# Filler matmuls on the tensor engine inside the MoE expert turn, ahead of the second up-projection's weight wait

A Trainium2 kernel in raw Bass, reviewed for correctness before it was run.

## The reference

~~~python
import math
import jax, jax.numpy as jnp
from jax import lax
import numpy as np
D_MODEL = 1024
BATCH = 1
SEQ = 256
DEPTH = 2
HEAD_DIM = 64
N_HEADS_A = 8
N_HEADS_B = 8
MOBA_BLOCK = 256
MOBA_TOPK = 3
MOBA_QCHUNK = 32
DILATED_PAIRS = ((128, 1), (512, 4), (2048, 16))
BAND_BLOCK = 128
ROPE_THETA = 10000.0
GDN_QK_HEADS = 8
GDN_V_HEADS = 16
GDN_HEAD_DIM = 128
GDN_CONV = 4
GDN_CHUNK = 64
N_EXPERTS = 32
N_GROUPS = 4
EXPERTS_PER_GROUP = N_EXPERTS // N_GROUPS
TOP_K = 2
D_FF_EXPERT = 512
MOE_BLOCK = 256
LN_EPS = 1e-5
NORM_EPS = 1e-6
NEG = -1e30
N_EVEN = (DEPTH + 1) // 2
N_ODD = DEPTH // 2
AB_HEADS = N_HEADS_A + N_HEADS_B
AB_IN = 3 * AB_HEADS * HEAD_DIM
AB_OUT = AB_HEADS * HEAD_DIM
GDN_QK = GDN_QK_HEADS * GDN_HEAD_DIM
GDN_V = GDN_V_HEADS * GDN_HEAD_DIM
GDN_CONV_CH = 2 * GDN_QK + GDN_V
GDN_IN = GDN_CONV_CH + GDN_V + 2 * GDN_V_HEADS
DEEPNORM_ALPHA = (2.0 * DEPTH) ** 0.25
DEEPNORM_BETA = (8.0 * DEPTH) ** -0.25
kernel_name = "moba_dilated_gdn_grouped_moe_deepnorm"
f32 = jnp.float32
def layer_norm(x, g, b):
    xf = x.astype(f32)
    mu = xf.mean(-1, keepdims=True)
    var = jnp.square(xf - mu).mean(-1, keepdims=True)
    return ((xf - mu) * lax.rsqrt(var + LN_EPS) * g.astype(f32) + b.astype(f32)).astype(x.dtype)
def rope_tables(seq_len, dim):
    inv = ROPE_THETA ** (-jnp.arange(0, dim, 2, dtype=f32) / dim)
    ang = jnp.arange(seq_len, dtype=f32)[:, None] * inv[None, :]
    return jnp.cos(ang), jnp.sin(ang)
def apply_rope(x, cos, sin):
    x1, x2 = jnp.split(x.astype(f32), 2, axis=-1)
    return jnp.concatenate([x1 * cos - x2 * sin, x2 * cos + x1 * sin], -1).astype(x.dtype)
def moba_attention(q, k, v):
    bsz, nh, seq, dh = q.shape
    nblk = -(-seq // MOBA_BLOCK)
    s_pad = nblk * MOBA_BLOCK
    pad = ((0, 0), (0, 0), (0, s_pad - seq), (0, 0))
    q, k, v = jnp.pad(q, pad), jnp.pad(k, pad), jnp.pad(v, pad)
    scale = dh ** -0.5
    kblk = k.reshape(bsz, nh, nblk, MOBA_BLOCK, dh)
    vblk = v.reshape(bsz, nh, nblk, MOBA_BLOCK, dh)
    kmean = kblk.astype(f32).mean(3)
    qblk = jnp.arange(s_pad) // MOBA_BLOCK
    gate = jnp.einsum('bhsd,bhnd->bhsn', q.astype(f32), kmean)
    fully_past = jnp.arange(nblk)[None, :] < qblk[:, None]
    gate = jnp.where(fully_past, gate, NEG)
    ksel = min(MOBA_TOPK, nblk)
    _, sel = lax.top_k(gate, ksel)
    valid = sel < qblk[:, None]
    nchunk = s_pad // MOBA_QCHUNK
    bi = jnp.arange(bsz)[:, None, None]
    hi = jnp.arange(nh)[None, :, None]
    n_sel = ksel * MOBA_BLOCK
    def to_chunks(t):
        return jnp.moveaxis(t.reshape(bsz, nh, nchunk, MOBA_QCHUNK, t.shape[-1]), 2, 0)
    def step(args):
        qc, selc, validc, c = args
        q0 = c * MOBA_QCHUNK
        ob = q0 // MOBA_BLOCK
        flat = selc.reshape(bsz, nh, MOBA_QCHUNK * ksel)
        kg = kblk[bi, hi, flat].reshape(bsz, nh, MOBA_QCHUNK, n_sel, dh)
        vg = vblk[bi, hi, flat].reshape(bsz, nh, MOBA_QCHUNK, n_sel, dh)
        s_sel = jnp.einsum('bhqd,bhqkd->bhqk', qc, kg).astype(f32) * scale
        s_sel = jnp.where(jnp.repeat(validc, MOBA_BLOCK, axis=-1), s_sel, NEG)
        kown = lax.dynamic_index_in_dim(kblk, ob, axis=2, keepdims=False)
        vown = lax.dynamic_index_in_dim(vblk, ob, axis=2, keepdims=False)
        s_own = jnp.einsum('bhqd,bhkd->bhqk', qc, kown).astype(f32) * scale
        causal = (ob * MOBA_BLOCK + jnp.arange(MOBA_BLOCK))[None, :] <= (q0 + jnp.arange(MOBA_QCHUNK))[:, None]
        s_own = jnp.where(causal, s_own, NEG)
        p = jax.nn.softmax(jnp.concatenate([s_sel, s_own], -1), axis=-1).astype(v.dtype)
        return (jnp.einsum('bhqk,bhqkd->bhqd', p[..., :n_sel], vg)
                + jnp.einsum('bhqk,bhkd->bhqd', p[..., n_sel:], vown))
    out = lax.map(step, (to_chunks(q), to_chunks(sel), to_chunks(valid), jnp.arange(nchunk)))
    out = jnp.moveaxis(out, 0, 2).reshape(bsz, nh, s_pad, dh)
    return out[:, :, :seq]
def band_attention(q, k, v, reach):
    *lead, seq_len, dh = q.shape
    w = BAND_BLOCK
    n = seq_len // w
    qb = q.reshape(*lead, n, w, dh)
    kb = k.reshape(*lead, n, w, dh)
    vb = v.reshape(*lead, n, w, dh)
    def with_prev(t):
        prev = jnp.concatenate([jnp.zeros_like(t[..., :1, :, :]), t[..., :-1, :, :]], axis=-3)
        return jnp.concatenate([prev, t], axis=-2)
    kc, vc = with_prev(kb), with_prev(vb)
    s = jnp.einsum('...nqd,...nkd->...nqk', qb, kc).astype(f32) * dh ** -0.5
    dist = (w + jnp.arange(w))[:, None] - jnp.arange(2 * w)[None, :]
    allowed = (dist >= 0) & (dist <= reach)
    first = (jnp.arange(n) == 0)[:, None, None] & (jnp.arange(2 * w) < w)[None, None, :]
    s = jnp.where(allowed[None] & ~first, s, NEG)
    m = s.max(-1, keepdims=True)
    e = jnp.exp(s - m)
    l = e.sum(-1, keepdims=True)
    o = jnp.einsum('...nqk,...nkd->...nqd', (e / l).astype(v.dtype), vc)
    lse = (m + jnp.log(l))[..., 0]
    return o.reshape(*lead, seq_len, dh), lse.reshape(*lead, seq_len)
def to_strided(t, dil, padded_len):
    bsz, nh, seq, dh = t.shape
    t = jnp.swapaxes(t.reshape(bsz, nh, seq // dil, dil, dh), 2, 3)
    return jnp.pad(t, ((0, 0), (0, 0), (0, 0), (0, padded_len - seq // dil), (0, 0)))
def dilated_attention(q, k, v):
    bsz, nh, seq, dh = q.shape
    outs, lses = [], []
    for window, dil in DILATED_PAIRS:
        sub_len = seq // dil
        padded_len = -(-sub_len // BAND_BLOCK) * BAND_BLOCK
        o, lse = band_attention(to_strided(q, dil, padded_len), to_strided(k, dil, padded_len),
                                to_strided(v, dil, padded_len), window // dil)
        outs.append(jnp.swapaxes(o[..., :sub_len, :], 2, 3).reshape(bsz, nh, seq, dh))
        lses.append(jnp.swapaxes(lse[..., :sub_len], 2, 3).reshape(bsz, nh, seq))
    wts = jax.nn.softmax(jnp.stack(lses), axis=0)
    return jnp.einsum('gbhs,gbhsd->bhsd', wts.astype(q.dtype), jnp.stack(outs))
def attention_mixer(x, w_in, w_out, cos, sin):
    bsz, seq, _ = x.shape
    h = (x @ w_in).reshape(bsz, seq, 3, AB_HEADS, HEAD_DIM)
    h = jnp.moveaxis(h, 1, 3)
    q = apply_rope(h[:, 0], cos, sin)
    k = apply_rope(h[:, 1], cos, sin)
    v = h[:, 2]
    o_a = moba_attention(q[:, :N_HEADS_A], k[:, :N_HEADS_A], v[:, :N_HEADS_A])
    o_b = dilated_attention(q[:, N_HEADS_A:], k[:, N_HEADS_A:], v[:, N_HEADS_A:])
    o = jnp.concatenate([o_a, o_b], axis=1)
    return jnp.swapaxes(o, 1, 2).reshape(bsz, seq, AB_OUT) @ w_out
def causal_dwconv(x, w):
    width = w.shape[0]
    return lax.conv_general_dilated(x, w[:, None, :].astype(x.dtype), window_strides=(1,),
                                    padding=[(width - 1, 0)], dimension_numbers=('NWC', 'WIO', 'NWC'),
                                    feature_group_count=x.shape[-1])
def l2norm(t):
    return t * lax.rsqrt(jnp.sum(t * t, -1, keepdims=True) + NORM_EPS)
def gated_delta_rule(q, k, v, g, beta):
    bsz, nh, seq, dk = q.shape
    dv = v.shape[-1]
    c = GDN_CHUNK
    n = seq // c
    q = q * dk ** -0.5
    q, k, v = (t.reshape(bsz, nh, n, c, t.shape[-1]) for t in (q, k, v))
    beta = beta.reshape(bsz, nh, n, c)[..., None]
    gc = jnp.cumsum(g.reshape(bsz, nh, n, c), axis=-1)
    ii = jnp.arange(c)
    lower = ii[:, None] >= ii[None, :]
    strict = ii[:, None] > ii[None, :]
    diff = gc[..., :, None] - gc[..., None, :]
    decay = jnp.where(lower, jnp.exp(jnp.where(lower, diff, 0.0)), 0.0)
    kb = k * beta
    l_mat = jnp.where(strict, jnp.einsum('...ik,...jk->...ij', kb, k) * decay, 0.0)
    a_mat = l_mat + jnp.eye(c, dtype=f32)
    rhs = jnp.concatenate([v * beta, kb * jnp.exp(gc)[..., None]], -1)
    sol = lax.linalg.triangular_solve(a_mat, rhs, left_side=True, lower=True, unit_diagonal=True)
    u, w = sol[..., :dv], sol[..., dv:]
    attn = jnp.einsum('...ik,...jk->...ij', q, k) * decay
    q_dec = q * jnp.exp(gc)[..., None]
    k_dec = k * jnp.exp(gc[..., -1:] - gc)[..., None]
    chunk_decay = jnp.exp(gc[..., -1])
    def step(state, xs):
        u_i, w_i, q_i, k_i, a_i, d_i = xs
        v_new = u_i - jnp.einsum('bhck,bhkv->bhcv', w_i, state)
        o_i = jnp.einsum('bhck,bhkv->bhcv', q_i, state) + jnp.einsum('bhcj,bhjv->bhcv', a_i, v_new)
        state = state * d_i[..., None, None] + jnp.einsum('bhck,bhcv->bhkv', k_i, v_new)
        return state, o_i
    xs = tuple(jnp.moveaxis(t, 2, 0) for t in (u, w, q_dec, k_dec, attn, chunk_decay))
    _, o = lax.scan(step, jnp.zeros((bsz, nh, dk, dv), f32), xs)
    return jnp.moveaxis(o, 0, 2).reshape(bsz, nh, seq, dv)
def gdn_mixer(x, w_in, conv_w, a_log, dt_bias, norm_g, w_out):
    bsz, seq, _ = x.shape
    h = x @ w_in
    qkv, z, b, a = jnp.split(h, [GDN_CONV_CH, GDN_CONV_CH + GDN_V, GDN_CONV_CH + GDN_V + GDN_V_HEADS], axis=-1)
    qkv = jax.nn.silu(causal_dwconv(qkv, conv_w))
    q, k, v = jnp.split(qkv, [GDN_QK, 2 * GDN_QK], axis=-1)
    rep = GDN_V_HEADS // GDN_QK_HEADS
    def heads(t, n):
        return jnp.swapaxes(t.astype(f32).reshape(bsz, seq, n, GDN_HEAD_DIM), 1, 2)
    q = jnp.repeat(l2norm(heads(q, GDN_QK_HEADS)), rep, axis=1)
    k = jnp.repeat(l2norm(heads(k, GDN_QK_HEADS)), rep, axis=1)
    v = heads(v, GDN_V_HEADS)
    beta = jnp.swapaxes(jax.nn.sigmoid(b.astype(f32)), 1, 2)
    g = -jnp.exp(a_log.astype(f32)) * jax.nn.softplus(a.astype(f32) + dt_bias.astype(f32))
    g = jnp.swapaxes(g, 1, 2)
    o = jnp.swapaxes(gated_delta_rule(q, k, v, g, beta), 1, 2)
    zf = z.astype(f32).reshape(bsz, seq, GDN_V_HEADS, GDN_HEAD_DIM)
    o = o * lax.rsqrt(jnp.mean(o * o, -1, keepdims=True) + NORM_EPS) * norm_g.astype(f32) * jax.nn.silu(zf)
    return o.reshape(bsz, seq, GDN_V).astype(x.dtype) @ w_out
def moe_ffn(x, router_w, router_bias, w1, w3, w2):
    bsz, seq, d = x.shape
    n_tok = bsz * seq
    xf = x.reshape(n_tok, d)
    scores = jax.nn.sigmoid(xf.astype(f32) @ router_w.astype(f32))
    sel = (scores + router_bias.astype(f32)).reshape(n_tok, N_GROUPS, EXPERTS_PER_GROUP)
    group_score = lax.top_k(sel, TOP_K)[0].sum(-1)
    grp = jnp.argmax(group_score, axis=-1)
    in_grp = jnp.take_along_axis(sel, grp[:, None, None], axis=1)[:, 0]
    _, local = lax.top_k(in_grp, TOP_K)
    expert = grp[:, None] * EXPERTS_PER_GROUP + local
    gate = jnp.take_along_axis(scores, expert, axis=1)
    gate = gate / gate.sum(-1, keepdims=True)
    n_asg = n_tok * TOP_K
    e_flat = expert.reshape(-1)
    tok_flat = jnp.repeat(jnp.arange(n_tok, dtype=jnp.int32), TOP_K)
    g_flat = gate.reshape(-1)
    order = jnp.argsort(e_flat)
    e_sorted = e_flat[order]
    counts = jnp.zeros((N_EXPERTS,), jnp.int32).at[e_flat].add(1)
    padded = (counts + MOE_BLOCK - 1) // MOE_BLOCK * MOE_BLOCK
    pad_end = jnp.cumsum(padded)
    pad_start = pad_end - padded
    cnt_start = jnp.cumsum(counts) - counts
    dest = pad_start[e_sorted] + jnp.arange(n_asg) - cnt_start[e_sorted]
    n_blocks = -(-n_asg // MOE_BLOCK) + N_EXPERTS
    cap = n_blocks * MOE_BLOCK
    slot_tok = jnp.full((cap,), n_tok, jnp.int32).at[dest].set(tok_flat[order])
    slot_gate = jnp.zeros((cap,), f32).at[dest].set(g_flat[order])
    block_expert = jnp.minimum(jnp.searchsorted(pad_end, jnp.arange(n_blocks) * MOE_BLOCK, side='right'),
                               N_EXPERTS - 1)
    x_pad = jnp.concatenate([xf, jnp.zeros((1, d), xf.dtype)], axis=0)
    xs = x_pad[slot_tok].reshape(n_blocks, MOE_BLOCK, d)
    def expert_block(args):
        xb, e = args
        hb = jax.nn.silu(xb @ w1[e]) * (xb @ w3[e])
        return hb @ w2[e]
    ys = lax.map(expert_block, (xs, block_expert)).reshape(cap, d)
    out = jnp.zeros((n_tok + 1, d), f32).at[slot_tok].add(ys.astype(f32) * slot_gate[:, None])
    return out[:n_tok].reshape(bsz, seq, d).astype(x.dtype)
def setup_inputs(seed: int = 0) -> dict:
    key = jax.random.key(seed)
    ks = jax.random.split(key, 20)
    def nrm(k, shape, scale):
        return jax.random.normal(k, shape, f32) * scale
    beta = DEEPNORM_BETA
    dt = jnp.exp(jax.random.uniform(ks[6], (N_ODD, GDN_V_HEADS), f32, math.log(1e-3), math.log(1e-1)))
    return {
        "x": nrm(ks[0], (BATCH, SEQ, D_MODEL), 1.0),
        "ab_w_in": nrm(ks[1], (N_EVEN, D_MODEL, AB_IN), D_MODEL ** -0.5),
        "ab_w_out": nrm(ks[2], (N_EVEN, AB_OUT, D_MODEL), beta * AB_OUT ** -0.5),
        "gdn_w_in": nrm(ks[3], (N_ODD, D_MODEL, GDN_IN), D_MODEL ** -0.5),
        "gdn_conv_w": nrm(ks[4], (N_ODD, GDN_CONV, GDN_CONV_CH), GDN_CONV ** -0.5),
        "gdn_a_log": jnp.log(jax.random.uniform(ks[5], (N_ODD, GDN_V_HEADS), f32, 1.0, 16.0)),
        "gdn_dt_bias": dt + jnp.log(-jnp.expm1(-dt)),
        "gdn_norm_g": 1.0 + nrm(ks[7], (N_ODD, GDN_HEAD_DIM), 0.02),
        "gdn_w_out": nrm(ks[8], (N_ODD, GDN_V, D_MODEL), beta * GDN_V ** -0.5),
        "mix_ln_g": 1.0 + nrm(ks[9], (DEPTH, D_MODEL), 0.02),
        "mix_ln_b": nrm(ks[10], (DEPTH, D_MODEL), 0.02),
        "router_w": nrm(ks[11], (D_MODEL, N_EXPERTS), D_MODEL ** -0.5),
        "router_bias": nrm(ks[12], (N_EXPERTS,), 0.01),
        "moe_w1": nrm(ks[13], (DEPTH, N_EXPERTS, D_MODEL, D_FF_EXPERT), D_MODEL ** -0.5),
        "moe_w3": nrm(ks[14], (DEPTH, N_EXPERTS, D_MODEL, D_FF_EXPERT), D_MODEL ** -0.5),
        "moe_w2": nrm(ks[15], (DEPTH, N_EXPERTS, D_FF_EXPERT, D_MODEL), beta * D_FF_EXPERT ** -0.5),
        "ffn_ln_g": 1.0 + nrm(ks[16], (DEPTH, D_MODEL), 0.02),
        "ffn_ln_b": nrm(ks[17], (DEPTH, D_MODEL), 0.02),
    }
def reference(x, ab_w_in, ab_w_out, gdn_w_in, gdn_conv_w, gdn_a_log, gdn_dt_bias, gdn_norm_g, gdn_w_out,
              mix_ln_g, mix_ln_b, router_w, router_bias, moe_w1, moe_w3, moe_w2, ffn_ln_g, ffn_ln_b):
    seq = x.shape[1]
    cos, sin = rope_tables(seq, HEAD_DIM)
    for layer in range(DEPTH):
        j = layer // 2
        if layer % 2 == 0:
            mix = attention_mixer(x, ab_w_in[j], ab_w_out[j], cos, sin)
        else:
            mix = gdn_mixer(x, gdn_w_in[j], gdn_conv_w[j], gdn_a_log[j], gdn_dt_bias[j], gdn_norm_g[j], gdn_w_out[j])
        x = layer_norm(DEEPNORM_ALPHA * x + mix, mix_ln_g[layer], mix_ln_b[layer])
        ffn = moe_ffn(x, router_w, router_bias, moe_w1[layer], moe_w3[layer], moe_w2[layer])
        x = layer_norm(DEEPNORM_ALPHA * x + ffn, ffn_ln_g[layer], ffn_ln_b[layer])
    return x
_drawn_inputs = setup_inputs
def setup_inputs(seed=0):
    import zlib
    import numpy as np
    out = dict(_drawn_inputs(seed))
    spreads = {}
    factors = {'gdn_norm_g': 8.0}
    for name, (base, spread) in spreads.items():
        noise = np.random.default_rng([zlib.crc32(name.encode()), seed]).standard_normal(out[name].shape)
        drawn = base * np.exp(spread * noise) if base else spread * noise
        out[name] = __import__('jax').numpy.asarray(drawn.astype(out[name].dtype))
    for name, factor in factors.items():
        out[name] = (out[name] * factor).astype(out[name].dtype)
    return out
~~~

## The kernel before

This version passed the check below.

Parts that the change does not touch are left out, as marked.

~~~python
from contextlib import ExitStack
import numpy as np
import concourse.bass as bass
from concourse import mybir
F32 = mybir.dt.float32
BF16 = mybir.dt.bfloat16
I32 = mybir.dt.int32
U32 = mybir.dt.uint32
U8 = mybir.dt.uint8
ALU = mybir.AluOpType
ACT = mybir.ActivationFunctionType
AX = mybir.AxisListType.X
P = 128
D = 1024
SEQ = 256
NT = SEQ // P
DJ = D // P
HALF = 512
ALPHA = (2.0 * 2) ** 0.25
LN_EPS = 1e-5
NEG = -1e30
DH = 64
HEADS = 16
PAIRS = HEADS // 2
ATT_SCALE = DH ** -0.5
GH = 8
VH = 16
GD = 128
GDN_EPS = 4e-6
TAPS = 4
QKV_CH = 4096
BLK = 32
INV = VH * NT
GROUPS = VH // 4
G_ROWS = 2 * 32 + VH
SOLVE_BANKS = (2, 3, 6, 7)
O_BANKS = ((4, 5), (6, 7), (0, 1), (2, 3))
EARLY = 5
GDN_COLS = (2, 3, 0, 1, 4, 5, 6, 7, 8, 9, 10, 11)
NE = 32
NG = 4
EG = NE // NG
CAP = 32
TILES = P // CAP
Q = D // TILES
FH = HALF // TILES
PASSES = SEQ // CAP
NIT = PASSES * NE
OWN_HEAD, OWN_MORE, OWN_STEP, OWN_LAST = 9, 20, 7, 2
QK_BANKS = (6, 3)
O_BANK = 7
ATT_OUT = 3
TURNS = 22
# ... lines 54 to 59 left out
RING = 6
SLOTS = 9
DEPTH = SLOTS // 3
GROUP = DEPTH
GDN_OUT = 4
# ... lines 65 to 72 left out
MOE_SLOTS = ((8, 6, 7, 3, 0, 1, 2, 4, 5), (8, 4, 5, 6, 7, 0, 1, 2, 3))
FIRST_LOADS = ((0, 4, 5, 6, 3, 1, 2, 7, 8), tuple(range(SLOTS)))
OWN = 27
HELD = {3 * OWN: SLOTS, 3 * OWN + 1: SLOTS + 2, 3 * OWN + 2: SLOTS + 1}
LN_AT = 3
def turn_of(e):
    return e - (e > OWN)
LN_FREE = 1 + max(e for e in range(NE) if e != OWN and turn_of(e) % DEPTH == LN_AT // 3)
# ... lines 81 to 101 left out
ATT_FILL, GDN_FILL, MOE_BASE = fill_counts()
COLS = {}
_at = 0
for _n, _w in (("ident", P), ("ones", P), ("upper", P), ("mask_a", 384), ("mask_b", 384), ("cos", 64), ("sin", 64),
               ("iota", CAP), ("uincl", P), ("alpha", P), ("stack", NE)):
    COLS[_n] = (_at, _w)
    _at += _w
N_CONST = _at
def tables():
    out = np.zeros((P, N_CONST), np.float32)
    p = np.arange(P)[:, None]
    def put(name, value):
        a, w = COLS[name]
        out[:, a:a + w] = value
    put("ident", p == np.arange(P)[None])
    put("alpha", ALPHA * (p == np.arange(P)[None]))
    put("ones", 1.0)
# ... lines 119 to 143 left out
def build(nc, a, out):
    with ExitStack() as ctx:
        def sb(name, shape, dt=F32):
            return ctx.enter_context(nc.sbuf_tensor(name, shape, dt))
        def sem(name):
            return ctx.enter_context(nc.semaphore(name))
# ... lines 150 to 155 left out
        arena = sb("arena", [P, 72 * 256])
        const = sb("const", [P, N_CONST])
        upper_b = sb("upper_b", [P, P], BF16)
        ones_b = sb("ones_b", [P, P], BF16)
# ... lines 160 to 169 left out
        psum = [ctx.enter_context(nc.psum_tensor(f"bank{i}", [P, HALF], F32)) for i in range(8)]
        def k(name):
            at, w = COLS[name]
            return const[:, at:at + w]
        ident = k("ident")
        def area(kb, shape, dt=F32, size=4):
            n = int(np.prod(shape)) * size // 4
# ... lines 177 to 249 left out
        TT = area(48, [INV, P])
# ... lines 251 to 254 left out
        TR = area(64, [INV, 2 * BLK])
        LA = ring[:, 3:6].rearrange("p s j f -> p (s j f)").rearrange("p (h w x c) -> p h w x c", h=VH, w=2, x=3)
        y_flat = xy[:, NT * D:]
        Lb = y_flat[:, 0:D].rearrange("p (i j) -> p i j", i=BLK)
        X = y_flat[:, D:2 * D].rearrange("p (i j) -> p i j", i=BLK)
        YS = y_flat[:, 0:D].rearrange("p (m j) -> p m j", m=INV)
# ... lines 261 to 285 left out
        wba = k("mask_a")[:, P:3 * P].rearrange("p (j n) -> p j n", j=DJ)
        cw_in = const[:, COLS["cos"][0]:COLS["cos"][0] + P]
        flag = sb("flag", [P, 2, 2], I32)
        ident_in, const_in, small_in, ln_in, gdn_in, out_done = (
# ... lines 290 to 361 left out
        def _(sp):
# ... lines 363 to 402 left out
            def load_more(layer):
# ... lines 404 to 406 left out
                with sp.If(over > CAP):
                    sp.wait_ge(fast[layer].y_ps, NE + fast[layer].e)
                    def load_expert(n, c, again=True):
                        for m, src in enumerate(expert_parts(layer, n % NE)):
                            if again:
# ... lines 412 to 421 left out
                with sp.Else():
                    sp.nop()
            sp.dma_start(ident, a["const"][:, 0:P]).then_inc(ident_in, 16)
            for t in range(NT):
                sp.dma_start(x[:, t], a["x"][0, t * P:(t + 1) * P, :]).then_inc(x_half[t], 16)
            src = rows(a["ab_w_in"][0], slice(0, HALF))
            for i in range(2):
                sp.dma_start(ring[:, slot_att(0), 4 * i:4 * i + 4], src[:, 4 * i:4 * i + 4]).then_inc(first_in[i], 16)
            sp.dma_start(const[:, P:], a["const"][:, P:]).then_inc(const_in, 16)
            for g in range(2):
                for w in range(3):
# ... lines 433 to 448 left out
                else:
                    sp.wait_ge(mix_ps, 4)
            load_experts(0, free_for_moe0, early)
            load_more(0)
            for u in range(12):
                if u < 3:
                    e, m = divmod(LN_AT + 1 + u, 3)
                    sp.wait_ge((fast[0].w1_used, fast[0].h_ps, fast[0].y_ps)[m], LN_FREE + e - LN_AT // 3)
                elif u < 11:
                    sp.wait_ge(cv_ps, 2 * (u - 3) + 2)
                else:
                    sp.wait_ge(z_ps, 2)
                col = GDN_COLS[u] * HALF
                load_gdn(u, rows(a["gdn_w_in"][0], slice(col, col + HALF)))
                if u == 2:
                    sp.wait_ge(fast[0].w1_used, OWN + 1)
                    load_unit(1, 3 * OWN)
            for g in range(2):
                for h in range(2):
                    u = 12 + 2 * g + h
                    if u < 15:
                        sp.wait_ge(z_ps, 2 * (u - 12) + 4)
                    else:
                        sp.wait_ge(s3_ps, GROUPS)
                        load_unit(1, 0)
                        sp.wait_ge(og_ps, 2 * GROUPS)
                    load_gdn(u, tiles(a["gdn_w_out"][0][g * D:(g + 1) * D], slice(h * HALF, (h + 1) * HALF)))
            def free_for_moe1(u):
                if u < 3:
                    sp.wait_ge(og_ps, 2 * GROUPS)
                elif u < 5:
                    sp.wait_ge(gt_ps, 2 * GROUPS)
                elif u < 7:
                    sp.wait_ge(mid_ps, u - 4)
                else:
                    sp.wait_ge(mix_ps, 12)
            load_experts(1, free_for_moe1, (0,))
            load_more(1)
            for t in range(NT):
                sp.wait_ge(x_ready, 7 + t)
                sp.dma_start(out[0, t * P:(t + 1) * P, :], x[:, t]).then_inc(out_done, 16)
            sp.wait_ge(out_done, 16 * NT)
        @block.gpsimd
        def _(pool):
            def load_ln(n, g, b):
                dst = lnp[n]
                pool.dma_start(dst[:, 0], g.partition_broadcast(P)).then_inc(ln_in, 16)
                pool.dma_start(dst[:, 1], b.partition_broadcast(P)).then_inc(ln_in, 16)
            nc.gpsimd.memset(head_one[:, 0:1], 0.0)
            nc.gpsimd.memset(head_one[:, 1:2], 1.0)
            nc.gpsimd.memset(head_one[:, 2:], 0.0)
            nc.gpsimd.memset(flag[:], 0).then_inc(init, 1)
            nc.gpsimd.memset(eps[:, 0:1], GDN_EPS)
            nc.gpsimd.memset(eps[:, 1:2], 1.5).then_inc(init, 1)
            pool.wait_ge(proj_ps, 1)
            pool.dma_start(rw[:], a["router_w"].rearrange("(c p) e -> p c e", p=P)).then_inc(small_in, 16)
            pool.dma_start(rbias[:], a["router_bias"].partition_broadcast(P)).then_inc(small_in, 16)
            pool.wait_ge(s_ps, HEADS)
            load_ln(0, a["mix_ln_g"][0], a["mix_ln_b"][0])
            pool.wait_ge(fast[0].h_ps, NE)
            pool.dma_start(cw_in, a["gdn_conv_w"][0].rearrange("w (c p) -> (w c) p", p=P)).then_inc(gdn_in, 16)
            nc.gpsimd.memset(ba_add[:, 0:VH], 0.0).then_inc(init, 1)
            src = a["gdn_w_in"][0][:, QKV_CH + 2048:QKV_CH + 2080]
            pool.dma_start(wba, src.rearrange("(p j) n -> p j n", j=DJ)).then_inc(gdn_in, 16)
            pool.dma_start(ba_add[:, VH:2 * VH], a["gdn_dt_bias"][0].partition_broadcast(P)).then_inc(gdn_in, 16)
            pool.dma_start(a_log, a["gdn_a_log"][0].partition_broadcast(P)).then_inc(gdn_in, 16)
            pool.dma_start(g_norm, a["gdn_norm_g"].rearrange("o d -> d o")).then_inc(gdn_in, 16)
            pool.wait_ge(x_ready, 4)
            for n in range(2):
                nc.gpsimd.memset(xc[:, n, :, 0:TAPS - 1], 0.0).then_inc(init, 1)
            nc.gpsimd.memset(X, 0.0).then_inc(init, 1)
            pool.wait_ge(init, 6)
            nc.gpsimd.memset(y_flat[:, D:2 * D:BLK + 1], 1.0).then_inc(init, 1)
            nc.gpsimd.memset(TT, 0.0).then_inc(init, 1)
            pool.wait_ge(vt_ps, GH)
            nc.gpsimd.memset(TR[0:BLK, :, BLK:2 * BLK], 0.0).then_inc(init, 1)
            pool.wait_ge(gt_ps, 2 * GROUPS)
            load_ln(2, a["mix_ln_g"][1], a["mix_ln_b"][1])
        @block.tensor
        def _(pe):
            mm, transpose = nc.tensor.matmul, nc.tensor.transpose
            def att_ready(u):
                pe.wait_ge(slot_full[slot_att(u)], 16 * ATT_FILL[u])
            def gdn_ready(u):
                pe.wait_ge(slot_full[slot_gdn(u)], 16 * GDN_FILL[u])
            def transpose_x(n, t):
                if n == 0:
                    pe.wait_ge(x_half[t], 16)
                elif n % 2 and t:
                    pe.wait_ge(x_first, n // 2 + 1)
                else:
                    pe.wait_ge(x_ready, 2 * (n - 1) + 1 + t)
                    if n == 2 and t:
                        pe.wait_ge(y_sb, 2 * n)
                for j in range(DJ):
                    if n % 2 and t and j == DJ // 2:
                        pe.wait_ge(x_ready, 2 * n)
                    of = x[:, t, j * P:(j + 1) * P] if n % 2 else x[:, t, j::DJ]
                    last = transpose(psum[xT_bank(n, 2 * t + j // 4)][:, j % 4 * P:(j % 4 + 1) * P], of, ident)
                    if j % 4 == 3:
                        last.then_inc(xT_ps, 1)
            def xT_ready(n, j):
                pe.wait_ge(xT_sb, 3 * n + 3)
                if j >= 4:
                    pe.wait_ge(xT_last, n + 1)
            def attention():
                pe.wait_ge(ident_in, 16)
                for t in range(NT):
                    transpose_x(0, t)
                order = [(0, 0), (0, 1), (0, 2), (1, 0), (1, 1), (1, 2)]
                qk = [n for n in range(6) if order[n][1] < 2]
                def project(n, t, js=range(DJ)):
                    if js[0] == 0:
                        if n:
                            att_ready(n)
                            if order[n - 1][1] < 2:
                                pe.wait_ge(rope_sb, 2 * qk.index(n - 1) + t + 1)
                            else:
                                pe.wait_ge(v_sb, 2 * (n // 3 - 1) + t + 1)
                    for j in js:
                        if n == 0:
                            xT_ready(0, j)
                            pe.wait_ge(first_in[j // 4], 16)
                        last = mm(psum[4 + t][:], xT[:, j, t * P:(t + 1) * P], ring[:, slot_att(n), j],
                                  start=(j == 0), stop=(j == DJ - 1))
                    if js[-1] == DJ - 1:
                        last.then_inc(proj_ps, 1)
                def transpose_qk(n, t):
                    i = qk.index(n)
                    pe.wait_ge(rope_sb, 2 * i + t + 1)
                    if i:
                        pe.wait_ge(qkT_sb, 2 * (i - 1) + t + 1)
                    for q in range(4):
                        last = transpose(psum[QK_BANKS[t]][:, q * P:(q + 1) * P], qk_tok[:, t, q * P:(q + 1) * P], ident)
                    last.then_inc(tr_ps, 1)
                def scores(pair):
                    if pair % 4 == 0:
                        pe.wait_ge(qkT_sb, 4 * (pair // 4 + 1))
                    if pair:
                        pe.wait_ge(s_read, 2 * pair)
                    for t in range(NT):
                        for e in range(2):
                            part = slice(e * DH, (e + 1) * DH)
                            last = mm(psum[e][:, t * P:(1 + 2 * t) * P], qkT[part, 0, pair, t * P:(t + 1) * P],
                                      qkT[part, 1, pair, 0:(t + 1) * P], start=True, stop=True)
                            if t:
                                last.then_inc(s_ps, 1)
                def transpose_p(h):
                    pe.wait_ge(p_sb, h + 1)
                    if h:
                        pe.wait_ge(pT_sb, h)
                    for q in range(3):
                        last = transpose(psum[2][:, q * P:(q + 1) * P], s_sb[:, h % 4, q * P:(q + 1) * P], ident)
                    last.then_inc(pT_ps, 1)
                def values(pair):
                    pe.wait_ge(pT_sb, 2 * pair + 2)
                    if pair % 4 == 0:
                        pe.wait_ge(v_sb, 2 * (pair // 4 + 1))
                    if pair:
                        pe.wait_ge(oT_sb, pair)
                    for t in range(NT):
                        for e in range(2):
                            h = 2 * pair + e
                            last = mm(psum[O_BANK][e * DH:(e + 1) * DH, t * P:SEQ], vtk[:, t, h * DH:(h + 1) * DH],
                                      pT[:, e, 2 * t * P:(2 + t) * P], start=(t == 0), stop=(t == 1))
                            if t:
                                last.then_inc(o_ps, 1)
                def output(t, h, cs):
                    for c in cs:
                        last = mm(psum[ATT_OUT + 2 * h + t][:], oT[:, c, t * P:(t + 1) * P], ring[:, slot_att(6 + h), c],
                                  start=(c == 0), stop=(c == PAIRS - 1))
# ... lines 620 to 634 left out
                        transpose_p(head_at(s - 3))
                    if s < 12:
                        project(3 + s // 4, s // 2 % 2, range(4 * (s % 2), 4 * (s % 2) + 4))
                    elif s < 20:
                        if s == 14:
                            pe.wait_ge(v_sb, 4)
                        if s == 12:
                            pe.wait_ge(qkT_sb, 8)
                            pe.wait_ge(oT_sb, PAIRS // 2)
                            for h in range(2):
                                att_ready(6 + h)
                        i = s - 12
                        output(i // 4, i // 2 % 2, range(2 * (i % 2), 2 * (i % 2) + 2))
                pe.wait_ge(oT_sb, PAIRS)
                for t in range(NT):
                    for h in range(2):
                        output(t, h, range(PAIRS // 2, PAIRS)).then_inc(mix_ps, 1)
            def router(layer):
                pe.wait_ge(small_in, 32)
                n = 1 + 2 * layer
                for t in range(NT):
                    transpose_x(n, t)
                    if t == 0:
                        pe.wait_ge(xT_sb, 3 * n + 2)
                        pe.wait_ge(y_sb, 2 * n)
                    for j in range(DJ):
                        if t:
                            xT_ready(n, j)
                        q = j % TILES
                        last = mm(psum[5 + 2 * t][q * NE:(q + 1) * NE, 0:P], rw[:, j], xT[:, j, t * P:(t + 1) * P],
                                  start=(j < TILES), stop=(j >= TILES), tile_position=(0, q * NE))
                    last.then_inc(lgT_ps, 1)
                for t in range(NT):
                    pe.wait_ge(lgT_sb, NT * layer + t + 1)
                    last = mm(psum[6][:, t * NE:(t + 1) * NE], lgT[:, t], k("stack"), start=True, stop=True)
                last.then_inc(lg_ps, 1)
                def residual(h):
                    mm(psum[h][:], k("alpha"), x[:, :, h * Q:(h + 1) * Q], start=True, stop=False)
                for h in range(3):
                    residual(h)
                pe.wait_ge(a_sb, layer + 1)
                r = psum[6]
                mm(r[:, 0:NE], upper_b[:], both_b[:, 0], start=True, stop=True)
                mm(r[:, NE:2 * NE], ones_b[:], both_b[:, 0], start=True, stop=False)
                mm(r[:, NE:2 * NE], upper_b[:], both_b[:, 1], start=False, stop=True)
                mm(r[:, 2 * NE:3 * NE], ones_b[:], both_b[:, 0], start=True, stop=False)
                mm(r[:, 2 * NE:3 * NE], ones_b[:], both_b[:, 1], start=False, stop=True).then_inc(rank_ps, 1)
                residual(3)
            def gather(s, b, wait):
                pe.wait_ge(s.pick, wait + s.e)
                for t in range(NT):
                    by_j = x[:, t].rearrange("p (q j) -> p j q", j=DJ)
                    for h in range(TILES):
                        last = mm(psum[4][h * CAP:(h + 1) * CAP, 0:Q].rearrange("p (c q) -> p c q", c=2), pick[:, b, t],
                           by_j[:, h::TILES], start=(t == 0), stop=(t == NT - 1), tile_position=(0, h * CAP))
                last.then_inc(s.gathered, 1)
                pe.wait_ge(s.gpick, wait + s.e)
                for t in range(NT):
                    last = transpose(psum[5][:, t * P:(t + 1) * P],
                                     gpick[:, b, t].rearrange("p d s -> p (d s)"), ident)
                last.then_inc(s.gpT_ps, 1)
            def turn_tokens(s, wait):
                pe.wait_ge(s.xe, wait)
                for c in range(2):
                    last = transpose(psum[4][:, Q + c * P:Q + (c + 1) * P], xe[:, c], ident)
                last.then_inc(s.hT_ps, 1)
            def scatter(s, b, wait, stop=False):
                pe.wait_ge(s.y, wait + s.g)
                pe.wait_ge(s.gpt, wait + s.g)
                for t in range(NT):
                    for h in range(TILES):
                        part = slice(h * CAP, (h + 1) * CAP)
                        last = mm(psum[h][:, t * Q:(t + 1) * Q], gpT[part, b, t], y_e[part], start=False, stop=stop and t == NT - 1,
                                  skip_group_check=not (stop and t == NT - 1), tile_position=(h * CAP, 0))
                return last
            def experts(s, steps, slot_of, full, whole):
                def turn(i, cs, ends):
                    for c in cs:
                        n, b = i * GROUP + c, c % GROUP
                        ends_here = ends and c == cs[-1]
                        slots = [slot_of(3 * (n if ends else c) + m) for m in range(3)]
                        filled = [full(i, c, m) for m in range(3)]
                        pe.wait_ge(s.xe, i * (2 * GROUP) + (2 * c + 2 + 2 * s.e))
                        pe.wait_ge(s.gpt, n + (2 + s.g))
                        for m in range(2):
                            pe.wait_ge(*filled[m])
                            for j in range(DJ):
                                for h in range(TILES):
                                    last = mm(psum[5][h * CAP:(h + 1) * CAP, m * FH:(m + 1) * FH], xeT[:, j],
                                              slot_tile(slots[m])[:, j, h // 2 * SEQ + h % 2:(h // 2 + 1) * SEQ:2],
                                              start=(j == 0), stop=(j == DJ - 1), tile_position=(0, h * CAP))
                            last.then_inc((s.w1_used, s.h_ps)[m], 1)
                        scatter(s, (b - 1) % GROUP, n + 1)
                        pe.wait_ge(s.hm, n + (1 + s.e))
                        transpose(psum[6][:, 0:P], hm, ident).then_inc(s.hT_ps, 1)
                        if not ends_here:
                            gather(s, (b + 1) % GROUP, n + 2)
                        pe.wait_ge(s.hT, n + (1 + s.e))
                        pe.wait_ge(*filled[2])
                        w2 = w2_view(slots[2])
                        for g in range(TILES):
                            for h in range(TILES):
                                last = mm(psum[7][h * CAP:(h + 1) * CAP, 0:Q], hT[:, g],
                                          w2[:, g // 2, g % 2, h * Q:(h + 1) * Q],
                                          start=(g == 0), stop=(g == TILES - 1), tile_position=(0, h * CAP))
                        last.then_inc(s.y_ps, 1)
                        if not ends_here:
                            turn_tokens(s, i * (2 * GROUP) + (2 * c + 3 + 2 * s.e))
                gather(s, 0, 1)
                turn_tokens(s, 1 + 2 * s.e)
                with pe.Fori(0, whole) as i:
                    turn(i, range(GROUP), False)
                turn(whole, range(steps - whole * GROUP), True)
                scatter(s, (steps - 1) % GROUP, steps + 1, True).then_inc(s.scattered, 1)
            def moe(layer):
                router(layer)
                def full(i, c, m):
                    if isinstance(i, int):
                        u = 3 * (i * GROUP + c) + m
                        slot = slot_moe(layer, u)
                        before = 0 if u in HELD else turn_of(u // 3) // DEPTH
                        return slot_full[slot], 16 * (MOE_BASE[layer][slot] + 1 + before)
                    slot = slot_moe(layer, 3 * c + m)
                    return slot_full[slot], i * 16 + 16 * (MOE_BASE[layer][slot] + 1)
                def more_ready(i, c, m):
                    each = 16 if m == 2 else 32
                    return more_full[layer][2 * c + m // 2], i * each + each
                experts(fast[layer], NE, lambda u: slot_moe(layer, u), full, OWN // GROUP)
                pe.wait_ge(flag_sb, layer + 1)
                over = pe.value_load(flag[0:1, layer, 0:1])
                with pe.If(over > CAP):
                    pe.wait_ge(more[layer].y, 1 + more[layer].g)
                    for h in range(TILES):
                        mm(psum[h][:], ident, y[:, :, h * Q:(h + 1) * Q], start=True, stop=False)
                    experts(more[layer], NIT - NE, lambda u: slot_more(layer, u), more_ready, (NIT - NE - 1) // GROUP)
                with pe.Else():
                    pe.nop()
                pe.sem_inc(mix_ps, 4)
            def conv_weights():
                pe.wait_ge(gdn_in, 80)
                transpose(psum[7][:, 0:P], cw_in, ident).then_inc(cw_ps, 1)
            def gdn():
                transpose_x(2, 0)
                conv_weights()
                transpose_x(2, 1)
                def gate_columns():
                    xT_ready(2, DJ - 1)
                    for j in range(DJ):
                        q = j % TILES
                        last = mm(psum[6][q * 32:(q + 1) * 32, 0:SEQ], wba[:, j], xT[:, j],
                                  start=(j < TILES), stop=(j >= TILES), tile_position=(0, q * 32))
                    last.then_inc(ba_ps, 1)
                def gate_tokens():
                    pe.wait_ge(ba_sb, 1)
                    for t in range(NT):
                        last = mm(psum[5][:, t * 32:(t + 1) * 32], ba_T[:, t * P:(t + 1) * P], k("stack"),
                                  start=True, stop=True)
                    last.then_inc(bt_ps, 1)
                def decay_sums():
                    pe.wait_ge(g_sb, 1)
                    col, row = psum[5][:, 64:96], psum[4][0:VH, 0:SEQ]
                    mm(col[:, 0:VH], k("uincl"), decay[:, 0], start=True, stop=True)
                    mm(col[:, VH:], k("ones"), decay[:, 0], start=True, stop=False)
                    mm(col[:, VH:], k("uincl"), decay[:, 1], start=False, stop=True)
                    mm(row[:, 0:P], decay[:, 0], k("uincl"), start=True, stop=True)
                    mm(row[:, P:], decay[:, 0], k("ones"), start=True, stop=False)
                    mm(row[:, P:], decay[:, 1], k("uincl"), start=False, stop=True).then_inc(gr_ps, 1)
                def project(n, i):
                    if i == 0:
                        if n >= 2:
                            pe.wait_ge(xc_sb, 3 * (n - 1))
# ... lines 806 to 822 left out
                def turn_norms(w):
                    pe.wait_ge(nr_sb, w + 1)
                    for t in range(NT):
                        last = transpose(psum[2 + w][:, SEQ + t * P:SEQ + (t + 1) * P], norm_rows[w][:, t * P:(t + 1) * P], ident)
                    last.then_inc(nr_ps, 1)
                def decay_rows(hk):
# ... lines 829 to 833 left out
                    for e in range(2):
                        h = 2 * hk + e
                        bank = psum[6 + e][:, 0:384]
                        mm(bank, head_bf[0:G_ROWS, h:h + 1].to_broadcast([G_ROWS, P]),
                           g_row[0:G_ROWS].rearrange("p x c -> p (x c)"), start=True, stop=False)
                        last = mm(bank.rearrange("p (x c) -> p x c", x=3)[:, 0:3:2], mask_bf[:], ident_bf[:],
                                  start=False, stop=True)
                    last.then_inc(row_ps, 1)
                def products(w, hk):
# ... lines 843 to 848 left out
                    if hk == 0:
                        pe.wait_ge(si_sb, 4 * (w + 1))
                    bank = psum[4 + hk % 2]
                    mm(bank[:, 0:SEQ], gq[:, 0, hk, 0:P], gq[:, w, hk], start=True, stop=True)
                    mm(bank[:, SEQ:384], gq[:, 0, hk, P:SEQ], gq[:, w, hk, P:SEQ], start=True, stop=True).then_inc(kk_ps, 1)
                def v_tokens(m):
                    hk = m - 8
# ... lines 856 to 860 left out
                    for t in range(NT):
                        for e in range(2):
                            last = transpose(psum[2 + m % 2][:, (2 * t + e) * P:(2 * t + e + 1) * P],
                                             vT[:, m % 2, e, t * P:(t + 1) * P], ident)
                    last.then_inc(vt_ps, 1)
                def z_block(i):
# ... lines 867 to 913 left out
                for m in range(INV):
                    for q in (0, 2):
                        last = mm(place((2, 3), 16, m, part(q + 1)), low(m, part(q), part(q + 1)), TR[part(q), m, 0:BLK],
                                  start=True, stop=True, tile_position=(q * BLK, (q + 1) * BLK))
                    if m % 16 == 15:
                        last.then_inc(lv_ps, 1)
# ... lines 920 to 922 left out
                for m in range(INV):
                    if m % 16 == 0:
                        pe.wait_ge((lv_act, lv_dve)[m // 16], 2)
                    mm(place((4, 5), 16, m, part(1)), TT[part(1), m, part(1)], YS[part(1), m],
                       start=True, stop=True, tile_position=(BLK, BLK))
                    for q in (1, 3):
                        last = mm(place((4, 5), 16, m, part(q - 1)), YS[part(q), m], TT[part(q), m, part(q)],
                                  start=True, stop=True, tile_position=(q * BLK, (q - 1) * BLK))
                    if m % 16 == 15:
                        last.then_inc(lv_ps, 1)
# ... lines 933 to 935 left out
                for m in range(INV):
                    if m % 16 == 0:
                        pe.wait_ge((lv_act, lv_dve)[m // 16], 3)
                    last = mm(place((6, 7, 2, 3), 8, m, part(2, 2)), low(m, part(0, 2), part(2, 2)), TR[part(0, 2), m],
                              start=True, stop=True, tile_position=(0, 2 * BLK))
                    if m % 8 == 7:
                        last.then_inc(lv_ps, 1)
# ... lines 943 to 945 left out
                for m in range(INV):
                    if m % 16 == 0:
                        pe.wait_ge((lv_act, lv_dve)[m // 16], 7)
                    last = mm(place((4, 5, 6, 7), 8, m, part(0, 2)), YS2[part(2, 2), m], TT[part(2, 2), m, part(2, 2)],
                              start=True, stop=True, tile_position=(2 * BLK, 0))
                    if m % 8 == 7:
                        last.then_inc(lv_ps, 1)
                def solve(g, left, right):
                    for hh in range(4):
                        h = 4 * g + hh
                        last = mm(psum[SOLVE_BANKS[g]][:, hh * P:(hh + 1) * P], left(h), right(h), start=True, stop=True)
                    return last
                def read_out(g, t):
# ... lines 959 to 975 left out
                def gated_transpose(i):
                    g, t = i // 2, i % 2
                    pe.wait_ge(go_sb, 4 * (i + 1))
                    for hh in range(4):
                        last = transpose(psum[O_BANKS[g][t]][:, hh * P:(hh + 1) * P], go[:, 4 * g + hh, t], ident)
                    last.then_inc(gt_ps, 1)
                for i in range(1, 2 * GROUPS):
# ... lines 983 to 1013 left out
        def _(act):
# ... lines 1015 to 1101 left out
            def gdn():
# ... lines 1103 to 1107 left out
                def taps(n):
                    act.wait_ge(cv_ps, n + 1)
                    if n >= 2:
                        act.wait_ge(cv_sb, 2 * (n - 1))
                        act.wait_ge(si_sb, n - 1)
                    bank = psum[n % 2][:].rearrange("p (i t) -> p i t", i=2)
                    copy(xc[:, n % 2, :, TAPS - 1:], bank).then_inc(xc_sb, 1)
                    for i in range(2):
                        at = (TAPS - 1) * 32 + conv_block(n, i)
                        copy(cv[:, n % 2, i], bank[:, i], scale=cw[:, at:at + 1]).then_inc(xc_sb, 1)
                def decays(hk):
                    act.wait_ge(row_ps, hk + 1)
                    for e in range(2):
                        h = 2 * hk + e
                        bank = psum[6 + e][:, 0:384].rearrange("p (x c) -> p x c", x=3)
                        do(LA[:, h, 1, 0:2], bank[:, 0:2], ACT.Exp, bias=col_bias[:, 0, h:h + 1]).then_inc(dt_sb, 1)
                        do(LA[:, h, 1, 2], bank[:, 2], ACT.Exp, bias=col_bias[:, 1, h:h + 1]).then_inc(dt_sb, 1)
                def evacuate_v(hk):
                    act.wait_ge(vt_ps, hk + 1)
# ... lines 1127 to 1185 left out
                def part(q, n=1):
                    return slice(q * BLK, (q + n) * BLK)
                def tile_of(bank, per, rows_):
                    return psum[bank][rows_].rearrange("p (m j) -> p m j", m=per)
                act.wait_ge(lv_ps, 1)
                for q in (1, 3):
# ... lines 1192 to 1247 left out
        def _(dve):
# ... lines 1249 to 1303 left out
            def attention():
# ... lines 1305 to 1327 left out
                for s in range(TURNS):
# ... lines 1329 to 1353 left out
                    if s == 10:
# ... lines 1355 to 1357 left out
                        for x_ in range(2):
                            own(v.tensor_copy(ident_bf[:, x_], ident))
                        own(v.tensor_copy(head_bf[:], k("stack")[:, 0:VH]))
                layer_norm(0)
# ... lines 1362 to 1413 left out
            def experts(layer, s, steps, base):
# ... lines 1415 to 1485 left out
                with dve.Fori(0, whole) as i:
                    turn(i, range(GROUP), False)
                turn(whole, range(steps - whole * GROUP), True)
            def moe(layer):
                route(layer)
# ... lines 1491 to 1500 left out
            def gdn():
# ... lines 1502 to 1544 left out
                def decayed(w, hk):
# ... lines 1546 to 1548 left out
                    two = slice(2 * hk, 2 * hk + 2)
                    bank = psum[4 + hk % 2][:, 0:384].rearrange("p (x c) -> p x c", x=3)
                    v.tensor_tensor(out=LA[:, two, w], in0=bank.unsqueeze(1).to_broadcast([P, 2, 3, P]), in1=LA[:, two, 1],
                                    op=ALU.mult).then_inc(la_sb, 1)
                def z_gated(i):
# ... lines 1554 to 1640 left out
                for q in (0, 2):
                    inverse_out_T(q)
                def tile_of(bank, per, rows_):
                    return psum[bank][rows_].rearrange("p (m j) -> p m j", m=per)
                dve.wait_ge(lv_ps, 2)
                dve.wait_ge(TR_sb, 3)
# ... lines 1647 to 1693 left out
_INPUTS = ("x", "ab_w_in", "ab_w_out", "gdn_w_in", "gdn_conv_w", "gdn_a_log", "gdn_dt_bias", "gdn_norm_g", "gdn_w_out",
           "mix_ln_g", "mix_ln_b", "router_w", "router_bias", "moe_w1", "moe_w3", "moe_w2", "ffn_ln_g", "ffn_ln_b")
def kernel(**inputs):
    import concourse.bacc as bacc
    from concourse.bass_utils import run_bass_kernel_spmd
    nc = bacc.Bacc("TRN2", target_bir_lowering=False, num_devices=1, dynamic_dma_scratch_size=4096)
    const = tables()
    arrays = {name: np.ascontiguousarray(inputs[name]) for name in _INPUTS}
    arrays["const"] = const
    aps = {name: nc.dram_tensor(f"in_{name}", v.shape, mybir.dt.from_np(v.dtype), kind="ExternalInput").ap()
           for name, v in arrays.items()}
    out = nc.dram_tensor("out", (1, SEQ, D), F32, kind="ExternalOutput").ap()
# ... lines 1706 to 1709 left out
~~~

## The change

The expert turn waits on streamed weight slots, and an idle tensor engine falls back to its slower clock. The change adds a helper, `fill_wait`, that issues throwaway identity matmuls over constant columns. It runs eight of them between the `w1` and `w3` products, so the array stays busy while the next slot fills. The results go to the half of bank 7 that the down-projection does not use, and nothing reads them.

~~~diff
--- before.py
+++ after.py
@@ -530,8 +530,11 @@
             def att_ready(u):
                 pe.wait_ge(slot_full[slot_att(u)], 16 * ATT_FILL[u])
             def gdn_ready(u):
                 pe.wait_ge(slot_full[slot_gdn(u)], 16 * GDN_FILL[u])
+            def fill_wait(bank, count, a=0, b=4 * P):
+                for _ in range(count):
+                    mm(bank[:, a:b], ident, const[:, a:b], start=True, stop=True)
             def transpose_x(n, t):
                 if n == 0:
                     pe.wait_ge(x_half[t], 16)
                 elif n % 2 and t:
@@ -716,8 +719,10 @@
                         filled = [full(i, c, m) for m in range(3)]
                         pe.wait_ge(s.xe, i * (2 * GROUP) + (2 * c + 2 + 2 * s.e))
                         pe.wait_ge(s.gpt, n + (2 + s.g))
                         for m in range(2):
+                            if m == 1:
+                                fill_wait(psum[7], 8, Q, 2 * Q)
                             pe.wait_ge(*filled[m])
                             for j in range(DJ):
                                 for h in range(TILES):
                                     last = mm(psum[5][h * CAP:(h + 1) * CAP, m * FH:(m + 1) * FH], xeT[:, j],
~~~

## The check

The check is the build for the chip, then a run in the instruction-level simulator with its race detector on. The run must end, and the outputs must be finite and agree with the reference within bounds. The ways it can end:

A. it passes
B. a data race: two accesses to the same memory (SBUF, PSUM or DRAM) that nothing orders, a PSUM bank conflict among them
C. a semaphore race: a wait that different increments can meet, or an increment or clear that is not ordered with a wait and can change what the wait sees
D. deadlock or hang: instructions wait on each other for ever, whether the build finds the cycle, the simulator stops, or the run times out
E. NaN or inf turns up in an output or on the way
F. wrong values: finite, but they differ from the reference by more than the check allows
G. a read of memory that was never written or still holds another tile's data, or an access out of bounds
H. the build refuses the kernel: no space, an operand or instruction that the hardware rules do not allow, or a check of the builder such as low-precision accumulation
I. the chip stops the program with an error

## The review, before the run

**Shapes and operands, safe.** `Q` is 1024/4 = 256, so `fill_wait(psum[7], 8, Q, 2 * Q)` writes `psum[7][:, 256:512]`. That is 128 partitions by 256 fp32, inside one 2 KiB bank. The moving operand `const[:, 256:512]` is "upper" plus the first 128 columns of "mask_a". Both operands are fp32.

**Constants, safe as far as shown.** `wba` takes `mask_a[:, P:3*P]`, which is const columns 512:768. `cw_in` starts at column 1152. Neither overlaps 256:512. The DMA into `const[:, P:]` is the one that brings in "alpha" and "stack", which PE already reads in the router. Any mask value of -1e30 times 0 or 1 stays finite.

**Written bits, safe.** Each fill has `start=True`, which clears the bits of all of bank 7. The y group in that bank opens with `start=(g == 0)` and closes with `stop=(g == TILES - 1)` inside one turn, after the fills. No group is open across them. The scatter groups that do stay open are in banks 0 to 3. No value that is used changes.

**Semaphores, safe.** The fills carry no `then_inc` and add no wait, so counts and loop offsets stay as they were. No new wait cycle is possible. Eight 256-column fp32 matmuls per expert will not time the run out.

**Bank 7 against its reader: the doubtful place.** In turn n-1, PE writes y into `psum[7][..., 0:Q]` and signals `s.y_ps`. ScalarE or VectorE then evacuates it into `y_e` and raises `s.y`. In the old turn n, the first PE write to bank 7 was the w2 product. That came after `scatter(s, (b - 1) % GROUP, n + 1)`, whose `pe.wait_ge(s.y, wait + s.g)` proves that y of expert n-1 has been read out. The fills now stand before that scatter.

At the fill of turn n, PE has passed these waits:
- `s.xe` at 2n+2, offsets aside: `xeT` for expert n has been copied out.
- `s.gpt` at n+2: the gate transpose of expert n has been copied out. It was produced by `gather` in turn n-1, before the w2 product, so its copy need not come after y's.
- `filled[0]`, which is a weight DMA.
- From turn n-1, `s.y` at n only. That covers expert n-2.

So the `xeT` copy is the likeliest to imply the y read. PE raises `y_ps` and then runs `turn_tokens`, which leads to that copy. The order holds if the same engine evacuates y first and `xeT` second. It fails if the two evacuations are on different engines with no wait between them, or if the critical `xeT` copy goes first.

The engine code is not shown. The semaphores suggest a split: `xe` and `hT` use the `s.e` offset and share `hT_ps`, while `y` and `gpt` use `s.g` and are awaited together in `scatter`. `xeT` is on the critical path, and y is not needed until the late scatter. That favours separate engines, with nothing ordering y's read against the fill.

Using columns `Q:2*Q` keeps the bytes apart but not the bank. The Trainium skill's PSUM page says that a TensorE write and an engine read in the same bank and 32-partition quadrant collide even at disjoint columns. The fills cover all four quadrants.

The first case is n = 1. At n = 0 of layer 0's first `experts` call the earlier users of bank 7 are closed by `lgT_sb` and `oT_sb`. Bank 6 would have been closed: its last reader is the hT evacuation, which PE awaited with `s.hT` in turn n-1. Bank 4 is also closed, by `s.xe` at 2n+2.

**Least trust:** the fill into `psum[7]` ahead of the `s.y` wait. A pass needs the y copy ordered before one of the signals PE has waited for, or a detector that looks only at bytes or at actual overlap in time.

Chances: A 31%, B 62%, C 1%, D 1%, E 1%, F 1%, G 1%, H 1%, I 1%.

Forecast: B

## The result

The version failed with a data race.

~~~text
PsumBankConflict: PSUM bank conflict (core 0): PE WRITE(bank7) and the earlier DVE READ(bank7) both use PSUM bank 7, partitions 0-31, and nothing orders them: the earlier instruction is DVE instruction #209 and engine PE is only synchronized with DVE instructions through #208. Two engines may not access one 2048-byte PSUM bank within the same 32-partition quadrant at the same time, reads included and whether or not their bytes overlap (here partitions 0-127 on DVE and 0-127 on PE): the bank is one single-ported RAM per partition and the hardware does not arbitrate. On trn2 the NEFF runs to completion and NRT reports TRAINIUM_NC_ERROR_TYPE_PSUM_COLLISION (NRT_EXEC_COMPLETED_WITH_ERR, code 1004), a colliding read can return corrupted data and a colliding Activation or DVE write is mostly dropped; measured for every pairing of a PE write, an Activation read or write and a DVE read or write in one block, clean across quadrants and across banks. Order the two with a semaphore wait, or put them on different banks. (neuron-cc's scheduler fences such pairs, in a pass concourse does not run; Tile serializes the accesses to each PSUM bank.)
Prior Instruction I-6725 : DVE TensorCopy wait:S[moe_y_ps]>=R[DVE_tmp_6708] out=[dt.float32@const_set+832:[[1600, 128], [1, 256]]] in=[dt.float32@bank7_set:[[512, 128], [1, 256]]]  update:S[moe_own]++1
Current Instruction I-1207 :  PE Matmult out=[dt.float32@bank7_set+256:[[512, 128], [1, 256]]] in=[dt.float32@const_set+256:[[1600, 128], [1, 256]], dt.float32@const_set:[[1600, 128], [1, 128]]] start_tensor_calc=True stop_tensor_calc=True tile_size=(128, 128) tile_position=(0, 0) 
~~~

## The repair

A later version passed the same check. Against the failing version:

~~~diff
--- before.py
+++ after.py
@@ -525,21 +525,21 @@
             pool.wait_ge(gt_ps, 2 * GROUPS)
             load_ln(2, a["mix_ln_g"][1], a["mix_ln_b"][1])
         @block.tensor
         def _(pe):
             mm, transpose = nc.tensor.matmul, nc.tensor.transpose
             def att_ready(u):
                 pe.wait_ge(slot_full[slot_att(u)], 16 * ATT_FILL[u])
             def gdn_ready(u):
                 pe.wait_ge(slot_full[slot_gdn(u)], 16 * GDN_FILL[u])
-            def fill_wait(bank, count, a=0, b=4 * P):
+            def fill_wait(bank, count):
                 for _ in range(count):
-                    mm(bank[:, a:b], ident, const[:, a:b], start=True, stop=True)
+                    mm(bank[:, 0:3 * P], ident, const[:, 0:3 * P], start=True, stop=True)
             def transpose_x(n, t):
                 if n == 0:
                     pe.wait_ge(x_half[t], 16)
                 elif n % 2 and t:
                     pe.wait_ge(x_first, n // 2 + 1)
                 else:
                     pe.wait_ge(x_ready, 2 * (n - 1) + 1 + t)
                     if n == 2 and t:
                         pe.wait_ge(y_sb, 2 * n)
@@ -715,19 +715,19 @@
                     for c in cs:
                         n, b = i * GROUP + c, c % GROUP
                         ends_here = ends and c == cs[-1]
                         slots = [slot_of(3 * (n if ends else c) + m) for m in range(3)]
                         filled = [full(i, c, m) for m in range(3)]
                         pe.wait_ge(s.xe, i * (2 * GROUP) + (2 * c + 2 + 2 * s.e))
                         pe.wait_ge(s.gpt, n + (2 + s.g))
                         for m in range(2):
                             if m == 1:
-                                fill_wait(psum[7], 8, Q, 2 * Q)
+                                fill_wait(psum[6], 6)
                             pe.wait_ge(*filled[m])
                             for j in range(DJ):
                                 for h in range(TILES):
                                     last = mm(psum[5][h * CAP:(h + 1) * CAP, m * FH:(m + 1) * FH], xeT[:, j],
                                               slot_tile(slots[m])[:, j, h // 2 * SEQ + h % 2:(h // 2 + 1) * SEQ:2],
                                               start=(j == 0), stop=(j == DJ - 1), tile_position=(0, h * CAP))
                             last.then_inc((s.w1_used, s.h_ps)[m], 1)
                         scatter(s, (b - 1) % GROUP, n + 1)
                         pe.wait_ge(s.hm, n + (1 + s.e))
~~~

## Which parts matter

Each of these was run through the same check:

- only the part of the repair at lines 724 to 724 (from `fill_wait(psum[7], 8, Q, 2 * Q)`) of the failing version: passed the check

## Why

**The fault.** The added line `fill_wait(psum[7], 8, Q, 2 * Q)` makes PE write columns 256 to 511 of bank 7 on all 128 partitions. The message shows this write: output at `bank7_set+256`, 256 columns.

The same bank holds the down-projection result in columns 0 to 255. PE writes it at the end of a turn and raises `s.y_ps`. The message names the reader, a DVE TensorCopy that waits on `moe_y_ps` and copies 128 by 256 floats out of bank 7. The byte ranges differ, but the bank and the quadrants are the same, and the checker goes by those.

**Why nothing orders them.** Take turn n in code order. Before the fill, PE passes `pe.wait_ge(s.xe, ...)`, `pe.wait_ge(s.gpt, n + (2 + s.g))` and the first weight slot's wait. The wait that covers the y of expert n-1 is `pe.wait_ge(s.y, wait + s.g)` inside `scatter(s, (b - 1) % GROUP, n + 1)`, which stands after the `for m in range(2)` loop.

The last `s.y` wait that PE passed was in turn n-1, with argument n. The closing call `scatter(s, (steps - 1) % GROUP, steps + 1, True)` shows that argument k covers expert k-2. So at the fill PE knows that expert n-2 has been read out, and not expert n-1.

Before the change, the next PE write to bank 7 was the w2 product. It comes after the scatter, so the scatter's wait protected it. The fill moved the first write of the turn ahead of that wait. The message puts the gap at one instruction: the copy is DVE instruction #209, and PE is synchronized with DVE only through #208.

**The repair.** Its call line becomes `fill_wait(psum[6], 6)`. That line alone, put into the failing version, passed. There the helper still had its defaults `a=0, b=4 * P`, so the fills covered all 512 columns of bank 6.

Bank 6 works because of PE's own code. In the turn it receives `transpose(psum[6][:, 0:P], hm, ident)`, and later in that turn PE waits `pe.wait_ge(s.hT, n + (1 + s.e))` for the result. When the next turn's fill starts, that wait has passed. The turn's own hm transpose overwrites what the fill left in columns 0 to 127, and PE runs its matmuls in program order. The repair therefore cures the race: from the second turn on, the fill has a wait that covers the bank's last reader. In the first turn after the router, bank 6 last held the router's rank sums; their reader is not shown, and the passing run is the evidence there.

**What has nothing to do with it.** The helper's new signature and the narrower `0:3 * P` range are not needed, as the partial run shows. The count going from 8 to 6 is on the line that passed and was not run apart from the bank. By the code, a count adds no ordering, so the bank is what matters. Keeping bank 7 and placing the fills after the scatter should also be ordered (not run), but they would then no longer fill the wait before the second weight slot.

**Not settled.** The message does not give the loop trip. By the code, the first turn that can have an unread y from the same `experts` call is n = 1. What DVE #208 is, and which engine copies `xeT`, is not shown either.

## On a chip

It could do harm: the Trainium skill's PSUM page reports measured collisions between a TensorE write and a VectorE read of one bank and quadrant even at disjoint columns, with wrong data in the read and status 1004. Here that could corrupt the expert output copied into SBUF, but only if the copy and the fills overlap in time. Nothing shown settles how often they would, since the fills come after a whole `w1` product.

## The review in hindsight

The review forecast B and named the fault the tool reported. The deciding step was to list the waits PE had passed at the fill and to find "`s.y` at n only. That covers expert n-2", while the wait for expert n-1 still lay ahead in `scatter`. It then refused to let disjoint columns excuse the shared bank.

It left 31% on a pass because the consumer side was not shown and the detector might have gone by bytes or by overlap in time, and it leaned towards `y` and `xeT` being evacuated by separate engines. Of this, the message confirms only that `y` is copied by DVE. PE was ordered with DVE up to the instruction just before that copy, so the other case it named, one engine that runs the y copy too late, remains possible. The forecast did not depend on which of the two it was.

Its remark that bank 6 "would have been closed" by `s.hT` is the bank the passing version uses.

## What to carry to other kernels

When a PSUM write is added earlier in a loop body, find the wait that proved the bank's last reader was done, and check that the new write still comes after it. The old first write may have been covered by a wait that the new one now precedes. Unused columns of a bank are not free space: order is needed per bank and 32-partition quadrant, for writes whose result nobody reads as well. For scratch matmuls, look for a bank whose last evacuation PE has already awaited at that point, in the first turn as well as in later ones, and check that it holds no open accumulation group, since `start=True` clears the written bits of the whole bank in the quadrants it writes, and no value still to be read in the columns that the scratch matmuls write.
